# Two-layer macaron trunk with latent attention, short convolution and adaptive modulation

A Trainium2 kernel in Tile, and a series of changes to it. Each change is traced through the code, then its result is given.

The activations stay in SBUF as `x`, with features on partitions and the 256 positions along the free dimension. SP streams each weight chunk into a `raw` slot, ScalarE and VectorE split it into a float32r `hi` and a remainder `lo`, and `mm3` accumulates three TensorE products per tile in one of four two-bank `ps` slots. `ada` computes one modulation column per step on VectorE into `mods[l]`, in `ADA_ORDER`, spread over the FFN loops and layer 0's `mixer`; `prepare`, `scales` and `gate` read those columns. `rope` builds the cosine and sine rows on 128 partitions and regroups them through a DRAM tile into `tq` and `tk`. TensorE, SP and Pool keep program order throughout and VectorE and ScalarE keep it inside `ffn`; semaphores follow the traced reads and writes.

## The reference

~~~python
import jax, jax.numpy as jnp
from jax import lax
import numpy as np
D_MODEL = 1024
BATCH = 1
SEQ = 256
DEPTH = 2
MIX_WIDTH = D_MODEL
N_HEADS = 8
QK_NOPE_DIM = 64
QK_ROPE_DIM = 32
V_HEAD_DIM = 64
Q_LORA_RANK = 384
KV_LORA_RANK = 256
ATTN_WIDTH = N_HEADS * V_HEAD_DIM
ROPE_THETA = 10000.0
Q_BLOCK = 128
CONV_WIDTH = MIX_WIDTH - ATTN_WIDTH
CONV_GROUPS = 8
CONV_K = 3
PROJ_SPLITS = (Q_LORA_RANK, KV_LORA_RANK, QK_ROPE_DIM, CONV_WIDTH, CONV_WIDTH, CONV_WIDTH)
PROJ_WIDTH = sum(PROJ_SPLITS)
D_FF = 2816
FFN_RESIDUAL = 0.5
N_MOD = 9
EPS = 1e-6
kernel_name = "hybrid_mla_shortconv_macaron_adaln"
def rms_norm(x, g):
    xf = x.astype(jnp.float32)
    y = xf * lax.rsqrt(jnp.mean(xf * xf, axis=-1, keepdims=True) + EPS)
    return (y * g.astype(jnp.float32)).astype(x.dtype)
def modulate(h, shift, scale):
    return h * (1 + scale[:, None, :]) + shift[:, None, :]
def swiglu(h, w_gu, w_down):
    g, u = jnp.split(h @ w_gu, 2, axis=-1)
    return (jax.nn.silu(g) * u) @ w_down
def rope_tables(positions):
    inv_freq = 1.0 / (ROPE_THETA ** (jnp.arange(0, QK_ROPE_DIM, 2, dtype=jnp.float32) / QK_ROPE_DIM))
    ang = positions.astype(jnp.float32)[..., None] * inv_freq
    return jnp.cos(ang), jnp.sin(ang)
def apply_rope(x, cos, sin):
    x1, x2 = jnp.split(x.astype(jnp.float32), 2, axis=-1)
    c, s = cos[:, :, None, :], sin[:, :, None, :]
    return jnp.concatenate([x1 * c - x2 * s, x2 * c + x1 * s], axis=-1).astype(x.dtype)
def causal_attention(q, k, v):
    S = q.shape[1]
    scale = (QK_NOPE_DIM + QK_ROPE_DIM) ** -0.5
    outs = []
    for i in range(S // Q_BLOCK):
        kv_len = (i + 1) * Q_BLOCK
        qi = q[:, i * Q_BLOCK:kv_len]
        s = jnp.einsum('bqhd,bkhd->bhqk', qi, k[:, :kv_len]).astype(jnp.float32) * scale
        q_pos = i * Q_BLOCK + jnp.arange(Q_BLOCK)
        mask = jnp.arange(kv_len)[None, :] <= q_pos[:, None]
        p = jax.nn.softmax(jnp.where(mask, s, -jnp.inf), axis=-1)
        outs.append(jnp.einsum('bhqk,bkhd->bqhd', p.astype(v.dtype), v[:, :kv_len]))
    return jnp.concatenate(outs, axis=1)
def causal_short_conv(u, w):
    S = u.shape[1]
    up = jnp.pad(u, ((0, 0), (CONV_K - 1, 0), (0, 0)))
    y = w[0] * up[:, 0:S]
    for j in range(1, CONV_K):
        y = y + w[j] * up[:, j:j + S]
    return y
def hybrid_mixer(h, cos, sin, w_in, q_a_norm, w_uq, kv_a_norm, w_ukv, conv_w,
                 attn_out_norm, conv_out_norm, w_o):
    B, S, _ = h.shape
    proj = h @ w_in
    offs = np.cumsum(PROJ_SPLITS)[:-1].tolist()
    c_q, c_kv, k_pe, gate_b, gate_c, val = jnp.split(proj, offs, axis=-1)
    q = (rms_norm(c_q, q_a_norm) @ w_uq).reshape(B, S, N_HEADS, QK_NOPE_DIM + QK_ROPE_DIM)
    q_nope, q_pe = jnp.split(q, [QK_NOPE_DIM], axis=-1)
    q_pe = apply_rope(q_pe, cos, sin)
    kv = (rms_norm(c_kv, kv_a_norm) @ w_ukv).reshape(B, S, N_HEADS, QK_NOPE_DIM + V_HEAD_DIM)
    k_nope, v = jnp.split(kv, [QK_NOPE_DIM], axis=-1)
    k_pe = apply_rope(k_pe[:, :, None, :], cos, sin)
    q_full = jnp.concatenate([q_nope, q_pe], axis=-1)
    k_full = jnp.concatenate([k_nope, jnp.broadcast_to(k_pe, (B, S, N_HEADS, QK_ROPE_DIM))], axis=-1)
    attn = causal_attention(q_full, k_full, v).reshape(B, S, ATTN_WIDTH)
    conv = gate_b * causal_short_conv(gate_c * val, conv_w)
    merged = jnp.concatenate([rms_norm(attn, attn_out_norm), rms_norm(conv, conv_out_norm)], axis=-1)
    return merged @ w_o
def setup_inputs(seed: int = 0) -> dict:
    key = jax.random.key(seed)
    ks = iter(jax.random.split(key, 32))
    L, D = DEPTH, D_MODEL
    def nrm(shape, scale):
        return jax.random.normal(next(ks), shape, jnp.float32) * scale
    def gain(shape):
        return 1.0 + nrm(shape, 0.05)
    x = nrm((BATCH, SEQ, D), 1.0)
    c = nrm((BATCH, D), 1.0)
    offset = jax.random.randint(next(ks), (BATCH, 1), 0, 4096, dtype=jnp.int32)
    positions = offset + jnp.arange(SEQ, dtype=jnp.int32)[None, :]
    return {
        "x": x, "c": c, "positions": positions,
        "w_ada": nrm((L, D, N_MOD * D), 0.3 * D ** -0.5),
        "b_ada": nrm((L, N_MOD * D), 0.01),
        "ffn1_norm": gain((L, D)),
        "ffn1_w_gu": nrm((L, D, 2 * D_FF), D ** -0.5),
        "ffn1_w_down": nrm((L, D_FF, D), D_FF ** -0.5),
        "mix_norm": gain((L, D)),
        "w_in": nrm((L, D, PROJ_WIDTH), D ** -0.5),
        "q_a_norm": gain((L, Q_LORA_RANK)),
        "w_uq": nrm((L, Q_LORA_RANK, N_HEADS * (QK_NOPE_DIM + QK_ROPE_DIM)), Q_LORA_RANK ** -0.5),
        "kv_a_norm": gain((L, KV_LORA_RANK)),
        "w_ukv": nrm((L, KV_LORA_RANK, N_HEADS * (QK_NOPE_DIM + V_HEAD_DIM)), KV_LORA_RANK ** -0.5),
        "conv_w": nrm((L, CONV_K, CONV_WIDTH), CONV_K ** -0.5),
        "attn_out_norm": gain((L, ATTN_WIDTH)),
        "conv_out_norm": gain((L, CONV_WIDTH)),
        "w_o": nrm((L, MIX_WIDTH, D), MIX_WIDTH ** -0.5),
        "ffn2_norm": gain((L, D)),
        "ffn2_w_gu": nrm((L, D, 2 * D_FF), D ** -0.5),
        "ffn2_w_down": nrm((L, D_FF, D), D_FF ** -0.5),
        "final_norm": gain((D,)),
    }
def reference(x, c, positions, w_ada, b_ada, ffn1_norm, ffn1_w_gu, ffn1_w_down,
              mix_norm, w_in, q_a_norm, w_uq, kv_a_norm, w_ukv, conv_w,
              attn_out_norm, conv_out_norm, w_o, ffn2_norm, ffn2_w_gu, ffn2_w_down,
              final_norm):
    cos, sin = rope_tables(positions)
    c_act = jax.nn.silu(c)
    for l in range(DEPTH):
        mod = jnp.split(c_act @ w_ada[l] + b_ada[l], N_MOD, axis=-1)
        h = modulate(rms_norm(x, ffn1_norm[l]), mod[0], mod[1])
        x = x + FFN_RESIDUAL * (1 + mod[2])[:, None, :] * swiglu(h, ffn1_w_gu[l], ffn1_w_down[l])
        h = modulate(rms_norm(x, mix_norm[l]), mod[3], mod[4])
        y = hybrid_mixer(h, cos, sin, w_in[l], q_a_norm[l], w_uq[l], kv_a_norm[l], w_ukv[l],
                         conv_w[l], attn_out_norm[l], conv_out_norm[l], w_o[l])
        x = x + (1 + mod[5])[:, None, :] * y
        h = modulate(rms_norm(x, ffn2_norm[l]), mod[6], mod[7])
        x = x + FFN_RESIDUAL * (1 + mod[8])[:, None, :] * swiglu(h, ffn2_w_gu[l], ffn2_w_down[l])
    return rms_norm(x, final_norm)
_drawn_inputs = setup_inputs
def setup_inputs(seed=0):
    import zlib
    import numpy as np
    out = dict(_drawn_inputs(seed))
    spreads = {}
    factors = {'q_a_norm': 2.984, 'ffn2_norm': 2.702}
    for name, (base, spread) in spreads.items():
        noise = np.random.default_rng([zlib.crc32(name.encode()), seed]).standard_normal(out[name].shape)
        drawn = base * np.exp(spread * noise) if base else spread * noise
        out[name] = __import__('jax').numpy.asarray(drawn.astype(out[name].dtype))
    for name, factor in factors.items():
        out[name] = (out[name] * factor).astype(out[name].dtype)
    return out
~~~

## The kernel

This version passes the check below.

~~~python
import math
from contextlib import ExitStack
from fractions import Fraction
import numpy as np
import concourse.bass as bass
import concourse.tile as tile
from concourse import mybir
from concourse._compat import with_exitstack
F32 = mybir.dt.float32
F32R = mybir.dt.float32r
I32 = mybir.dt.int32
AF = mybir.ActivationFunctionType
ALU = mybir.AluOpType
AX = mybir.AxisListType
P = 128
L = 2
D = 1024
S = 256
KD = D // P
FF = 2816
NJ = FF // P
H = 8
QR = 384
KVR = 256
AW = 512
CW = 512
EPS = 1e-6
CH = 16 * P
NA = 72
SCALE = 96.0 ** -0.5
NEG = -1.0e30
ADA_ORDER = []
for _a, _b in ((1, 0), (2, None), (4, 3), (5, None), (7, 6), (8, None)):
    for _i in range(8):
        ADA_ORDER += [_a * 8 + _i] if _b is None else [_a * 8 + _i, _b * 8 + _i]
SM_L = NA + 8 * 3 + 3 + 2 + 12 + 4 + 4
C_MASK = 0
C_ID = 384
C_W = 512
O_FREQ = L * SM_L + 8
O_SGN = O_FREQ + 1
O_HPI = O_FREQ + 2
SM_W = O_FREQ + 3
INV_FREQ = [float.fromhex(v) for v in (
    "0x1.0000000000000p+0", "0x1.1feb340000000p-1", "0x1.43d1360000000p-2", "0x1.6c310e0000000p-3",
    "0x1.99999a0000000p-4", "0x1.ccab840000000p-5", "0x1.030dc60000000p-5", "0x1.235a720000000p-6",
    "0x1.47ae140000000p-7", "0x1.7089380000000p-8", "0x1.9e7c700000000p-9", "0x1.d22a500000000p-10",
    "0x1.0624de0000000p-10", "0x1.26d42c0000000p-11", "0x1.4b96c00000000p-12", "0x1.74eea60000000p-13")]
TWO_PI = 2 * Fraction("3.14159265358979323846264338327950288419716939937510582097494459")
MAGIC = 12582912.0
def _parts(value, lsbs):
    out = []
    rest = Fraction(value)
    for b in lsbs:
        q = Fraction(round(rest * 2 ** b), 2 ** b)
        out.append(float(q))
        rest -= q
    out.append(float(np.float32(float(rest))))
    return out
def _centred(value):
    v = Fraction(value)
    return v - round(v / TWO_PI) * TWO_PI
def _consts():
    c = np.zeros((P, C_W), np.float32)
    q = np.arange(P)[:, None]
    k = np.arange(P)[None, :]
    tri = np.where(k <= q, 0.0, NEG)
    c[:, 0:128] = tri
    c[:, 256:384] = tri
    c[:, C_ID:C_ID + P] = np.eye(P)
    return c
def _const_cols():
    r = np.arange(P)
    c = np.zeros((P, 3), np.float32)
    c[:, 0] = np.array(INV_FREQ, np.float32)[r // 8]
    c[:, 1] = -1.0
    c[:, 2] = np.float32(math.pi / 2)
    return c
@with_exitstack
def trunk(ctx: ExitStack, tc, x_d, c_d, pos_d, small_d, cst_d, ada_d, gu1_d, dn1_d, win_d, up_d, wo_d, gu2_d, dn2_d, out_d):
    nc = tc.nc
    one = ctx.enter_context(tc.tile_pool(name="one", bufs=1))
    wp = ctx.enter_context(tc.tile_pool(name="wp", bufs=3))
    wk = ctx.enter_context(tc.tile_pool(name="wk", bufs=2))
    drp = ctx.enter_context(tc.tile_pool(name="drp", bufs=1, space=bass.MemoryType.DRAM))
    psp = ctx.enter_context(tc.tile_pool(name="psp", bufs=4, space=bass.MemoryType.PSUM))
    ctx.enter_context(tc.manual_schedule(engines={mybir.EngineType.PE, mybir.EngineType.SP, mybir.EngineType.Pool}))
    uid = [0]
    def nm(s):
        uid[0] += 1
        return f"{s}_{uid[0]}"
    def f32(ap):
        return ap.bitcast(F32)
    def ps_tile():
        return psp.tile([P, 2, 512], F32, tag="ps", name=nm("ps"))
    def work(shape, tag, bufs=2, dt=F32):
        return wk.tile(shape, dt, tag=tag, name=nm(tag), bufs=bufs)
    x = one.tile([P, KD, S], F32, name="x")
    cb = one.tile([P, D], F32, name="cb")
    small = one.tile([P, SM_W], F32, name="small")
    cst = one.tile([P, C_W], F32, name="cst")
    uH = one.tile([P, KD, S + 2], F32R, name="uH")
    uL = one.tile([P, KD, S], F32R, name="uL")
    ones = one.tile([P, P], F32, name="ones")
    tq = one.tile([P, S], F32, name="tq")
    tk = one.tile([P, S], F32, name="tk")
    pi = one.tile([P, 32], I32, name="pi")
    nc.sync.dma_start(pi, pos_d)
    nc.sync.dma_start(small, small_d)
    nc.sync.dma_start(x[:, 0:4, :], x_d[:, 0:4, :])
    nc.sync.dma_start(x[:, 4:8, :], x_d[:, 4:8, :])
    nc.sync.dma_start(cb, c_d.partition_broadcast(P))
    nc.gpsimd.memset(ones, 1.0)
    nc.gpsimd.memset(tq[0:64, :], 1.0)
    def sm(l, off, n=1):
        return small[:, l * SM_L + off:l * SM_L + off + n]
    O_N = {0: NA, 1: NA + 8, 2: NA + 16}
    O_QN, O_KVN, O_CW, O_AN, O_CN = NA + 24, NA + 27, NA + 29, NA + 41, NA + 45
    mods = [one.tile([P, NA], F32, name=f"mod{l}") for l in range(L)]
    order = [(l, t) for l in range(L) for t in ADA_ORDER]
    ada_pos = [0]
    ada_tiles = []
    def ada_load(upto):
        while len(ada_tiles) < min(upto, len(order) // 2):
            c = len(ada_tiles)
            a = wk.tile([P, 2, D], F32, tag="ada", name=nm("ada"), bufs=2)
            nc.sync.dma_start(a.rearrange("p a b -> p (a b)"), ada_d[order[2 * c][0], c % (NA // 2)])
            ada_tiles.append(a)
    def ada(n):
        for _ in range(n):
            i = ada_pos[0]
            if i >= len(order):
                break
            ada_pos[0] += 1
            l, t = order[i]
            ada_load(i // 2 + 1)
            a = ada_tiles[i // 2][:, i % 2, :]
            nc.vector.tensor_tensor_reduce(out=a, in0=a, in1=cb, scale=1.0, scalar=sm(l, t),
                                           op0=ALU.mult, op1=ALU.add, accum_out=mods[l][:, t:t + 1])
        ada_load(ada_pos[0] // 2 + 1)
    stream = []
    for l in range(L):
        stream += [(gu1_d[l, j], CH, 2) for j in range(NJ)]
        stream += [(dn1_d[l, j], CH, 2) for j in range(11)]
        up = [(up_d[l, :, CH + 768 * q:CH + 768 * (q + 1)], 768, 1) for q in range(4)]
        wi = [(win_d[l, j], CH, 2) for j in range(9)]
        stream += wi[0:4] + [(up_d[l, :, 0:CH], CH, 2)] + up[0:1] + wi[4:6] + up[1:2] + wi[6:9] + up[2:4]
        stream += [(wo_d[l, j], CH, 2) for j in range(4)]
        stream += [(gu2_d[l, j], CH, 2) for j in range(NJ)]
        stream += [(dn2_d[l, j], CH, 2) for j in range(11)]
    raws = []
    parts = []
    done = set()
    taken = [0]
    def fetch(upto):
        while len(raws) < min(upto, len(stream)):
            raw = wp.tile([P, CH], F32, tag="raw", name=nm("raw"), bufs=3)
            nc.sync.dma_start(raw[:, :stream[len(raws)][1]], stream[len(raws)][0])
            raws.append(raw)
    def split_next(limit):
        i = len(parts)
        if i >= min(limit, len(stream)) or (i >= 3 and i - 3 not in done):
            return None
        fetch(i + 1)
        n, cuts = stream[i][1], stream[i][2]
        hi = wp.tile([P, CH], F32R, tag="hi", name=nm("hi"), bufs=3)
        lo = wp.tile([P, CH], F32R, tag="lo", name=nm("lo"), bufs=3)
        raw = raws[i]
        parts.append((hi, lo))
        c = n // cuts
        zs = [slice(q * c, (q + 1) * c) for q in range(cuts)]
        def sub(z):
            nc.vector.tensor_tensor(lo[:, z], raw[:, z], f32(hi[:, z]), ALU.subtract)
        def hi_():
            for z in zs:
                nc.scalar.activation(hi[:, z], raw[:, z], AF.Copy)
        return [hi_] + [lambda z=z: sub(z) for z in zs]
    def chunk(ahead=2):
        i = taken[0]
        taken[0] += 1
        while True:
            t = split_next(i + 1 + ahead)
            if t is None:
                break
            for f in t:
                f()
        assert len(parts) > i
        return parts[i]
    def finish(i=None):
        done.add(taken[0] - 1 if i is None else i)
    def mm3(dst, w, t, aH, aL, first, last, ext=0):
        hi, lo = w
        n = S + ext
        wh = hi[:, t * P:(t + 1) * P]
        wl = lo[:, t * P:(t + 1) * P]
        nc.tensor.matmul(dst[:, :n], wh, aH[:, :n], start=first, stop=False, skip_group_check=True)
        nc.tensor.matmul(dst[:, :S], wh, aL, start=False, stop=False, skip_group_check=True)
        nc.tensor.matmul(dst[:, :n], wl, aH[:, :n], start=False, stop=last, skip_group_check=True)
    class Stat:
        def __init__(self, n):
            self.acc = None
            self.n = n
        def add(self, src):
            if self.acc is None:
                self.acc = work([P, S], "acc", 2)
                nc.scalar.activation(self.acc, src, AF.Square)
            else:
                sq = work([P, S], "sq", 2)
                nc.scalar.activation(sq, src, AF.Square)
                nc.vector.tensor_tensor(self.acc, self.acc, sq, ALU.add)
        def rstd(self, tag, bufs=1, fill=None):
            ps = ps_tile()[:, 0, :S]
            nc.tensor.matmul(ps, ones, self.acc, start=True, stop=True)
            me = work([P, S], "rs_me", 1)
            nc.vector.tensor_scalar(me, ps, 1.0 / self.n, EPS, ALU.mult, ALU.add)
            y = work([P, S], "rs_y", 1)
            nc.scalar.activation(y, me, AF.Abs_reciprocal_sqrt)
            if fill is not None:
                fill()
            a = work([P, S], "rs_a", 1)
            nc.vector.scalar_tensor_tensor(a, y, -0.5, y, ALU.mult, ALU.mult)
            nc.vector.tensor_tensor(a, a, me, ALU.mult)
            r = work([P, S], tag, bufs)
            nc.vector.scalar_tensor_tensor(r, a, 1.5, y, ALU.add, ALU.mult)
            return r
    def split(dH, dL, src, scale=None):
        if scale is None:
            nc.scalar.activation(dH, src, AF.Copy)
            nc.vector.tensor_tensor(dL, src, f32(dH), ALU.subtract)
        else:
            nc.scalar.activation(dH, src, AF.Copy, scale=scale)
            nc.vector.scalar_tensor_tensor(dL, src, scale, f32(dH), ALU.mult, ALU.subtract)
    class Pre:
        def __init__(self, l, sub):
            self.l, self.sub = l, sub
            self.gs = work([P, 8], "gs", 2)
            self.stat = Stat(D)
        def shift(self, k, n=1):
            return mods[self.l][:, 3 * self.sub * 8 + k:3 * self.sub * 8 + k + n]
        def scales(self, k, n):
            m0 = (3 * self.sub + 1) * 8 + k
            nc.vector.scalar_tensor_tensor(self.gs[:, k:k + n], mods[self.l][:, m0:m0 + n], 1.0,
                                           sm(self.l, O_N[self.sub] + k, n), ALU.add, ALU.mult)
        def prepare(self):
            self.scales(0, KD)
            hcol = uH[:, :, S:S + 1].squeeze(2)
            lcol = uH[:, :, S + 1:S + 2].squeeze(2)
            nc.scalar.activation(hcol, self.shift(0, KD), AF.Copy)
            nc.vector.tensor_tensor(lcol, self.shift(0, KD), f32(hcol), ALU.subtract)
        def tile(self, k):
            split(uH[:, k, :S], uL[:, k, :], x[:, k, :], self.gs[:, k:k + 1])
            self.stat.add(x[:, k, :])
    def gate(l, sub, f):
        g = work([P, 8], "gate", 2)
        m0 = (3 * sub + 2) * 8
        nc.vector.tensor_scalar(g, mods[l][:, m0:m0 + 8], 1.0, f, ALU.add, ALU.mult)
        return g
    def ffn(l, sub, pre, nxt, n_gu, n_dn, first=False):
        with tc.manual_schedule(engines={mybir.EngineType.DVE, mybir.EngineType.Activation}):
            ffn_body(l, sub, pre, nxt, n_gu, n_dn, first)
    def run(fs):
        for f in fs or []:
            f()
    def ffn_body(l, sub, pre, nxt, n_gu, n_dn, first):
        def start(j, pg, pu, r):
            sg = work([P, S], "sg", 2)
            if first:
                nc.scalar.activation(sg, pg, AF.Silu)
                return lambda: nc.vector.tensor_tensor(sg, pu, sg, ALU.mult), sg
            b = work([P, 2], "gb", 2)
            nc.vector.tensor_reduce(b, pg[:, :, S:S + 2], AX.X, ALU.add)
            g2 = work([P, 2, S], "g2", 2)
            nc.vector.tensor_tensor(g2, pg[:, :, :S], r.unsqueeze(1).to_broadcast([P, 2, S]), ALU.mult)
            nc.scalar.activation(sg, g2[:, 0, :], AF.Silu, bias=b[:, 0:1])
            return (lambda: nc.vector.scalar_tensor_tensor(sg, g2[:, 1, :], b[:, 1:2], sg, ALU.add, ALU.mult)), sg
        def hi_act(j, sg):
            nc.scalar.activation(aH[:, j, :], sg, AF.Copy)
        def lo_act(j, sg):
            nc.vector.tensor_tensor(aL[:, j, :], sg, f32(aH[:, j, :]), ALU.subtract)
        def evac(e, n_ada, sp):
            sp = sp or [None, None, None]
            if sp[0]:
                sp[0]()
            if e is None:
                ada(n_ada)
                run([f for f in sp[1:] if f])
                return
            mul, sg = start(*e)
            ada(n_ada)
            run(sp[1:2] if sp[1] else [])
            mul()
            hi_act(e[0], sg)
            run(sp[2:3] if sp[2] else [])
            lo_act(e[0], sg)
        j0 = 0
        todo = []
        if first:
            ro = rope()
            run(ro[:12])
            ro = ro[12:]
            xr = one.tile([P, NJ, S], F32, tag="aL", name=nm("xr"))
            for k in range(KD):
                pre.stat.add(x[:, k, :])
            nc.scalar.activation(cb, cb, AF.Silu)
            ada_load(1)
            fetch(1)
            r = pre.stat.rstd("r", fill=lambda: ada(1))
            pts = [ps_tile() for _ in range(4)]
            ada(1)
            for k in range(KD):
                nc.vector.tensor_tensor(xr[:, k, :], x[:, k, :], r, ALU.mult)
                pre.scales(k, 1)
                hf = work([P, S], "sg", 2)
                nc.vector.tensor_scalar(hf, xr[:, k, :], pre.gs[:, k:k + 1], pre.shift(k), ALU.mult, ALU.add)
                nc.scalar.activation(uH[:, k, :S], hf, AF.Copy)
                sp = split_next(k + 1)
                sp[0]()
                if k + 1 < KD:
                    ada_load(k + 2)
                    fetch(k + 2)
                    ada(1)
                nc.vector.tensor_tensor(uL[:, k, :], hf, f32(uH[:, k, :S]), ALU.subtract)
                run(sp[1:2])
                if k + 1 < KD:
                    ada(1)
                run(sp[2:])
                run(ro[:5])
                ro = ro[5:]
                w = chunk(0)
                for j in range(8):
                    for h in range(2):
                        mm3(pts[j // 2][:, h, (j % 2) * S:(j % 2 + 1) * S], w, 2 * j + h, uH[:, k, :], uL[:, k, :],
                            k == 0 and j % 2 == 0, k == KD - 1)
                finish()
            nc.sync.dma_start(cst, cst_d)
            j0 = 8
        aH = one.tile([P, NJ, S], F32R, tag="aH", name=nm("aH"))
        aL = one.tile([P, NJ, S], F32R, tag="aL", name=nm("aL"))
        if first:
            run(ro)
            run(split_next(taken[0] + 1))
            run(split_next(taken[0] + 2))
            for j in range(8):
                z = slice((j % 2) * S, (j % 2 + 1) * S)
                todo.append((j, pts[j // 2][:, 0, z], pts[j // 2][:, 1, z], None))
        r = None
        ada0 = ada_pos[0]
        for j in range(j0, NJ):
            w = chunk(0)
            fetch(taken[0] + 3)
            pt = ps_tile()
            for k in range(KD):
                for h in range(2):
                    mm3(pt[:, h, :], w, 2 * k + h, uH[:, k, :], uL[:, k, :], k == 0, k == KD - 1, 0 if first else 2)
            while len(todo) > 1:
                evac(todo.pop(0), 0, None)
            n = ada0 + n_gu * (j - j0 + 1) // (NJ - j0) - ada_pos[0]
            sp = split_next(taken[0] + 2)
            evac(todo.pop(0) if todo else None, n, sp)
            finish()
            if r is None and not first:
                r = pre.stat.rstd("r")
            todo.append((j, pt[:, 0, :S], pt[:, 1, :S], None) if first else (j, pt, None, r))
        ada0 = ada_pos[0]
        for m in range(KD):
            ps = ps_tile()[:, 0, :S]
            for k in range(NJ):
                t = m * NJ + k
                if t % 16 == 0:
                    w = chunk(0)
                    fetch(taken[0] + 3)
                    n = ada0 + n_dn * (t // 16 + 1) // 11 - ada_pos[0]
                    if todo:
                        evac(todo.pop(0), n, split_next(taken[0] + 2))
                    else:
                        run(split_next(taken[0] + 2))
                        ada(n)
                    if t == 0:
                        g = gate(l, sub, 0.5)
                        if nxt is not None:
                            nxt.prepare()
                mm3(ps, w, t % 16, aH[:, k, :], aL[:, k, :], k == 0, k == NJ - 1)
                if t % 16 == 15:
                    finish()
            nc.vector.scalar_tensor_tensor(x[:, m, :], ps, g[:, m:m + 1], x[:, m, :], ALU.mult, ALU.add)
            if nxt is not None:
                nxt.tile(m)
            else:
                fin.add(x[:, m, :])
    def mixer(l, pre, nxt):
        mf = one.tile([P, NJ, S], F32, tag="aH", name=nm("mf"))
        mr = one.tile([P, NJ, S], F32R, tag="aL", name=nm("mr"))
        ckv, cq, kp, conv, V, K = mf[:, 0:2], mf[:, 2:5], mf[:, 0], mf[:, 5:9], mf[:, 9:13], mf[:, 13:21]
        attn = mf[:, 0:4]
        ckvH, ckvL, cqH, cqL = mr[:, 0:2], mr[:, 2:4], mr[:, 4:7], mr[:, 7:10]
        atH, atL, cvH, cvL = mr[:, 0:4], mr[:, 10:14], mr[:, 14:18], mr[:, 18:22]
        Vv = V.rearrange("p a b -> p (a b)")
        ident = cst[:, C_ID:C_ID + P]
        st = {"r": None, "n": 0}
        def proj2():
            w = chunk()
            pt = ps_tile()
            for i in range(2):
                for k in range(KD):
                    mm3(pt[:, i, :], w, i * KD + k, uH[:, k, :], uL[:, k, :], k == 0, k == KD - 1, 2)
            finish()
            if st["r"] is None:
                st["r"] = pre.stat.rstd("r")
            b = work([P, 2], "pb", 4)
            nc.vector.tensor_reduce(b, pt[:, :, S:S + 2], AX.X, ALU.add)
            g2 = work([P, 2, S], "g2", 2)
            nc.vector.tensor_tensor(g2, pt[:, :, :S], st["r"].unsqueeze(1).to_broadcast([P, 2, S]), ALU.mult)
            return [(g2[:, i, :], b[:, i:i + 1]) for i in range(2)]
        def plain(dst, gb):
            nc.scalar.activation(dst, gb[0], AF.Identity, bias=gb[1])
        skv, sq_, scv, sat = Stat(KVR), Stat(QR), Stat(CW), Stat(AW)
        part = {}
        def conv_in(gb):
            i, s = divmod(st["n"], 3)
            st["n"] += 1
            if s == 0:
                part["c"] = work([P, S], "cc", 3)
                plain(part["c"], gb)
            elif s == 1:
                cp = work([P, S + 2], "cpad", 2)
                nc.gpsimd.memset(cp[:, 0:2], 0.0)
                nc.vector.scalar_tensor_tensor(cp[:, 2:], gb[0], gb[1], part["c"], ALU.add, ALU.mult)
                wc = [sm(l, O_CW + 4 * q + i) for q in range(3)]
                y = work([P, S], "cy", 2)
                nc.scalar.activation(y, cp[:, 0:S], AF.Copy, scale=wc[0])
                nc.vector.scalar_tensor_tensor(y, cp[:, 1:S + 1], wc[1], y, ALU.mult, ALU.add)
                nc.vector.scalar_tensor_tensor(y, cp[:, 2:S + 2], wc[2], y, ALU.mult, ALU.add)
                part["y"] = y
            else:
                nc.vector.scalar_tensor_tensor(conv[:, i, :], gb[0], gb[1], part["y"], ALU.add, ALU.mult)
                scv.add(conv[:, i, :])
        def conv2():
            for gb in proj2():
                conv_in(gb)
            if l == 0:
                ada(2)
        def cq_in(i, gb):
            plain(cq[:, i, :], gb)
            sq_.add(cq[:, i, :])
            split(cqH[:, i, :], cqL[:, i, :], cq[:, i, :], sm(l, O_QN + i))
        for i, gb in enumerate(proj2()):
            plain(ckv[:, i, :], gb)
            skv.add(ckv[:, i, :])
        for i, gb in enumerate(proj2()):
            cq_in(i, gb)
        rkv = skv.rstd("rh", 2)
        gb = proj2()
        cq_in(2, gb[0])
        kp = work([P, S], "cv", 2)
        plain(kp, gb[1])
        kt = work([P, S], "cy", 2)
        nc.vector.tensor_tensor(kt[64:128, :], kp[0:64, :], tk[0:64, :], ALU.mult)
        nc.vector.tensor_tensor(kp[64:128, :], kp[64:128, :], tk[64:128, :], ALU.mult)
        nc.vector.tensor_tensor(kt[64:128, :], kt[64:128, :], kp[64:128, :], ALU.add)
        for i in range(2):
            n = work([P, S], "nt", 2)
            nc.vector.scalar_tensor_tensor(n, ckv[:, i, :], sm(l, O_KVN + i), rkv, ALU.mult, ALU.mult)
            split(ckvH[:, i, :], ckvL[:, i, :], n)
        nc.scalar.activation(K[64:128, :, :], kt[64:128, :].unsqueeze(1).to_broadcast([64, H, S]), AF.Copy)
        conv2()
        rq = sq_.rstd("rh", 2)
        tqr = work([P, S], "tqr", 1)
        nc.vector.tensor_tensor(tqr, tq, rq, ALU.mult)
        wu = chunk()
        pn = ps_tile()
        for i in range(4):
            dst = pn[:, i // 2, (i % 2) * S:(i % 2 + 1) * S]
            for k in range(2):
                mm3(dst, wu, 2 * i + k, ckvH[:, k, :], ckvL[:, k, :], k == 0, k == 1)
        for e in range(2):
            nc.scalar.activation(K[0:64, e::2, :], pn[64 * e:64 * e + 64].rearrange("p a (b s) -> p (a b) s", s=S), AF.Copy)
        pv = ps_tile()
        for tb in range(2):
            z = slice(tb * P, (tb + 1) * P)
            for k in range(2):
                vs = slice(1024 + k * 512, 1024 + (k + 1) * 512)
                nc.tensor.matmul(pv[:, tb, :], ckvH[:, k, z], wu[0][:, vs], start=(k == 0), stop=False)
                nc.tensor.matmul(pv[:, tb, :], ckvH[:, k, z], wu[1][:, vs], start=False, stop=False)
                nc.tensor.matmul(pv[:, tb, :], ckvL[:, k, z], wu[0][:, vs], start=False, stop=(k == 1))
        finish()
        nc.scalar.activation(Vv, pv.rearrange("p a b -> p (a b)"), AF.Copy)
        hd = [dict() for _ in range(H)]
        wq = [None]
        SL = (slice(0, 128), slice(128, 384))
        def q_part(h):
            if h % 2 == 0:
                wq[0] = (chunk(), taken[0] - 1)
            d = hd[h]
            d["ps"] = ps_tile()
            q = d["ps"][:, 1, :]
            for k in range(3):
                mm3(q, wq[0][0], (h % 2) * 3 + k, cqH[:, k, :], cqL[:, k, :], k == 0, k == 2)
            if h % 2 == 1:
                finish(wq[0][1])
            d["q"] = work([P, S], "qh", 2)
            nc.vector.tensor_tensor(d["q"], q[:, :S], tqr, ALU.mult)
        def s_part(h):
            d = hd[h]
            sc, q = d["ps"][:, 0, :], d["q"]
            nc.tensor.matmul(sc[:, SL[0]], q[:, 0:128], K[:, h, 0:128], start=True, stop=True)
            nc.tensor.matmul(sc[:, SL[1]], q[:, 128:256], K[:, h, :], start=True, stop=True, skip_group_check=True)
            e = d["e"] = work([P, 384], "e", 3)
            mx = work([P, 2], "mx", 2)
            ls = work([P, 2], "ls", 2)
            for b in range(2):
                nc.vector.tensor_tensor_reduce(out=e[:, SL[b]], in0=sc[:, SL[b]], in1=cst[:, C_MASK:C_MASK + 384][:, SL[b]],
                                               scale=SCALE, scalar=-3.0e38, op0=ALU.add, op1=ALU.max,
                                               accum_out=mx[:, b:b + 1])
            nc.vector.tensor_scalar(mx, mx, -1.0, None, ALU.mult)
            for b in range(2):
                nc.scalar.activation(e[:, SL[b]], e[:, SL[b]], AF.Exp, bias=mx[:, b:b + 1], accum_out=ls[:, b:b + 1])
            nc.vector.reciprocal(ls, ls)
            for b in range(2):
                nc.vector.tensor_scalar(e[:, SL[b]], e[:, SL[b]], ls[:, b:b + 1], None, ALU.mult)
        def t_part(h):
            d = hd[h]
            pt = d["ps"][:, 1, :]
            for b in range(3):
                nc.tensor.transpose(pt[:, b * P:(b + 1) * P], d["e"][:, b * P:(b + 1) * P], ident)
            d["pT"] = work([P, 384], "pT", 2)
            nc.scalar.activation(d["pT"], pt[:, 0:384], AF.Copy)
        def av_part(h):
            d = hd[h]
            o = (h % 2) * 64
            av = d["ps"][o:o + 64, 0, :]
            pT = d["pT"]
            nc.tensor.matmul(av[:, 0:256], Vv[:, h * 64:(h + 1) * 64], pT[:, 0:256], start=True, stop=False,
                             skip_group_check=True)
            nc.tensor.matmul(av[:, 128:256], Vv[:, 512 + h * 64:512 + (h + 1) * 64], pT[:, 256:384], start=False,
                             stop=True, skip_group_check=True)
            nc.scalar.activation(attn[o:o + 64, h // 2, :], av[:, :S], AF.Copy)
            if h % 2 == 1:
                sat.add(attn[:, h // 2, :])
        def head_norm(r_, src, off, dH, dL):
            for i in range(4):
                n = work([P, S], "nt", 2)
                nc.vector.scalar_tensor_tensor(n, src[:, i, :], sm(l, off + i), r_, ALU.mult, ALU.mult)
                split(dH[:, i, :], dL[:, i, :], n)
        acc = []
        wo = {}
        def wo_part(half, m, zH, zL):
            if not acc:
                acc.extend([ps_tile(), ps_tile()])
            if m % 4 == 0:
                wo["w"] = chunk()
            dst = acc[m // 4][:, (m % 4) // 2, (m % 2) * S:(m % 2 + 1) * S]
            for k in range(4):
                mm3(dst, wo["w"], (m % 4) * 4 + k, zH[:, k, :], zL[:, k, :],
                    half == 0 and k == 0 and m % 2 == 0, half == 1 and k == 3)
            if m % 4 == 3:
                finish()
            if half == 1 and m % 2 == 1:
                for q in (m - 1, m):
                    dst = acc[q // 4][:, (q % 4) // 2, (q % 2) * S:(q % 2 + 1) * S]
                    nc.vector.scalar_tensor_tensor(x[:, q, :], dst, g[:, q:q + 1], x[:, q, :], ALU.mult, ALU.add)
                    nxt.tile(q)
        q_part(0)
        conv2()
        s_part(0)
        q_part(1)
        conv2()
        t_part(0)
        s_part(1)
        q_part(2)
        av_part(0)
        conv2()
        t_part(1)
        s_part(2)
        q_part(3)
        av_part(1)
        conv2()
        conv2()
        t_part(2)
        s_part(3)
        q_part(4)
        av_part(2)
        s_part(4)
        q_part(5)
        t_part(3)
        rcv = scv.rstd("rh", 2)
        head_norm(rcv, conv, O_CN, cvH, cvL)
        s_part(5)
        av_part(3)
        q_part(6)
        t_part(4)
        s_part(6)
        av_part(4)
        q_part(7)
        t_part(5)
        s_part(7)
        av_part(5)
        g = gate(l, 1, 1.0)
        nxt.prepare()
        wo_part(0, 0, cvH, cvL)
        wo_part(0, 1, cvH, cvL)
        t_part(6)
        wo_part(0, 2, cvH, cvL)
        av_part(6)
        t_part(7)
        wo_part(0, 3, cvH, cvL)
        av_part(7)
        for m in range(4, KD):
            wo_part(0, m, cvH, cvL)
            if m == 5:
                rat = sat.rstd("rh", 2)
        head_norm(rat, attn, O_AN, atH, atL)
        for m in range(KD):
            wo_part(1, m, atH, atL)
    def rope():
        ops = []
        def do(f, *a):
            ops.append(lambda: f(*a))
        ts = nc.vector.tensor_scalar
        stt = nc.vector.scalar_tensor_tensor
        def w(tag, bufs):
            return one.tile([P, 32], F32, name=nm("ro"))
        ang = w("cc", 3)
        do(nc.vector.tensor_copy, ang, pi)
        do(ts, ang, ang, small[:, O_FREQ:O_FREQ + 1], None, ALU.mult)
        def rnd(dst, src, f):
            do(ts, dst, src, f, MAGIC, ALU.mult, ALU.add)
            do(ts, dst, dst, MAGIC, None, ALU.subtract)
        def fma(dst, a, f, b):
            do(stt, dst, a, f, b, ALU.mult, ALU.add)
        k, n, r, tot = w("cc", 3), w("cv", 2), w("cv", 2), w("cy", 2)
        pp = _parts(TWO_PI, (9, 20))
        inv2pi = float(np.float32(float(1 / TWO_PI)))
        for i, e in enumerate((20, 9)):
            rnd(n, ang, 2.0 ** -e)
            fma(ang, n, -(2.0 ** e), ang)
            c = _centred(2 ** e)
            cp = _parts(c, (9, 20))
            rnd(k, n, float(np.float32(float(c / TWO_PI))))
            dst = tot if i == 0 else r
            do(ts, dst, n, cp[0], None, ALU.mult)
            fma(dst, k, -pp[0], dst)
            for q in range(1, 3):
                fma(dst, n, cp[q], dst)
                fma(dst, k, -pp[q], dst)
        do(nc.vector.tensor_tensor, tot, tot, r, ALU.add)
        qq = _parts(TWO_PI, (12, 27))
        def red(v):
            rnd(k, v, inv2pi)
            for q in qq:
                fma(v, k, -q, v)
        red(ang)
        do(nc.vector.tensor_tensor, tot, tot, ang, ALU.add)
        red(tot)
        do(ts, tot, tot, 3.1415925, -3.1415925, ALU.min, ALU.max)
        do(stt, ang, tot, -1.0, tot, ALU.mult, ALU.max)
        tr = one.tile([P, 3, 32], F32, name="tr")
        sc = drp.tile([3, P, 32], F32, name="sc")
        ops.append(lambda: nc.scalar.activation(tr[:, 0, :], ang, AF.Sin, bias=small[:, O_HPI:O_HPI + 1], scale=-1.0))
        ops.append(lambda: nc.scalar.activation(tr[:, 1, :], tot, AF.Sin, scale=small[:, O_SGN:O_SGN + 1]))
        ops.append(lambda: nc.scalar.activation(tr[:, 2, :], tot, AF.Sin))
        def spread():
            nc.gpsimd.dma_start(sc.rearrange("c p i -> p c i"), tr)
            v = sc.rearrange("c (f b) i -> c f (b i)", b=8)
            for q, t in enumerate((0, 0, 1, 2)):
                nc.gpsimd.dma_start(tq[64 + 16 * q:80 + 16 * q, :], v[t])
            for q, t in enumerate((1, 2, 1, 2, 0, 0, 0, 0)):
                nc.gpsimd.dma_start(tk[16 * q:16 * q + 16, :], v[t])
        ops.append(spread)
        return ops
    fin = Stat(D)
    pre = Pre(0, 0)
    for l in range(L):
        p1, p2 = Pre(l, 1), Pre(l, 2)
        if l == 0:
            ffn(l, 0, pre, p1, 24, 15, first=True)
        else:
            ffn(l, 0, pre, p1, 21, 17)
        mixer(l, p1, p2)
        pre = Pre(l + 1, 0) if l + 1 < L else None
        if l == 0:
            ffn(l, 2, p2, pre, 23, 17)
        else:
            ffn(l, 2, p2, pre, 0, 0)
    r = fin.rstd("r")
    for m in range(KD):
        y = work([P, S], "cc", 3)
        nc.vector.scalar_tensor_tensor(y, x[:, m, :], small[:, L * SM_L + m:L * SM_L + m + 1], r, ALU.mult, ALU.mult)
        nc.sync.dma_start(out_d[:, m, :], y)
def _tiles(w):
    k, m = w.shape[-2:]
    w = w.reshape(w.shape[:-2] + (k // P, P, m // P, P))
    return np.swapaxes(w, -3, -2)
def _layout(a):
    g = {}
    g["x"] = np.ascontiguousarray(a["x"][0].T.reshape(KD, P, S).transpose(1, 0, 2))
    g["c"] = np.ascontiguousarray(a["c"][0])
    g["pos"] = np.ascontiguousarray(np.broadcast_to(a["positions"][0].reshape(8, 32), (16, 8, 32)).reshape(P, 32))
    cols = []
    for l in range(L):
        for name in ("b_ada", "ffn1_norm", "mix_norm", "ffn2_norm", "q_a_norm", "kv_a_norm"):
            cols.append(a[name][l].reshape(-1, P).T)
        for j in range(3):
            cols.append(a["conv_w"][l, j].reshape(-1, P).T)
        for name in ("attn_out_norm", "conv_out_norm"):
            cols.append(a[name][l].reshape(-1, P).T)
    cols.append(a["final_norm"].reshape(-1, P).T)
    cols.append(_const_cols())
    g["small"] = np.ascontiguousarray(np.concatenate(cols, axis=1))
    g["cst"] = _consts()
    wt = a["w_ada"].transpose(0, 2, 1).reshape(L, NA, P, D)[:, ADA_ORDER]
    g["ada"] = np.ascontiguousarray(wt.reshape(L, NA // 2, 2, P, D).transpose(0, 1, 3, 2, 4).reshape(L, NA // 2, P, 2 * D))
    for f in (1, 2):
        t = _tiles(a[f"ffn{f}_w_gu"]).reshape(L, KD, 2, NJ, P, P)
        w = t.transpose(0, 3, 4, 1, 2, 5).reshape(L, NJ, P, CH)
        if f == 1:
            head = w[0, :8].reshape(8, P, 8, 2, P).transpose(2, 1, 0, 3, 4).reshape(1, 8, P, CH)
            w = np.concatenate([np.concatenate([head, w[:1, 8:]], axis=1), w[1:]], axis=0)
        g[f"gu{f}"] = np.ascontiguousarray(w)
        t = _tiles(a[f"ffn{f}_w_down"]).transpose(0, 2, 1, 3, 4).reshape(L, 11, 16, P, P)
        g[f"dn{f}"] = np.ascontiguousarray(t.transpose(0, 1, 3, 2, 4).reshape(L, 11, P, CH))
    w = a["w_in"]
    kv, kpe, q = w[:, :, QR:QR + KVR], w[:, :, QR + KVR:QR + KVR + 32], w[:, :, :QR]
    sw = np.concatenate([kpe[:, :, 16:], kpe[:, :, :16]], axis=2)
    parts = [kv, q, sw, sw, kpe, kpe]
    o = QR + KVR + 32
    for i in range(4):
        for s in (1, 2, 0):
            parts.append(w[:, :, o + s * CW + i * P:o + s * CW + (i + 1) * P])
    t = _tiles(np.concatenate(parts, axis=2))
    t = t.transpose(0, 2, 1, 3, 4).reshape(L, 9, 16, P, P)
    g["win"] = np.ascontiguousarray(t.transpose(0, 1, 3, 2, 4).reshape(L, 9, P, CH))
    uk = a["w_ukv"].reshape(L, 2, P, H, 128)
    nope = uk[..., :64].reshape(L, 2, P, 4, P).transpose(0, 2, 3, 1, 4).reshape(L, P, 1024)
    v = uk[..., 64:].reshape(L, 2, P, 512).transpose(0, 2, 1, 3).reshape(L, P, 1024)
    uq = a["w_uq"].reshape(L, 3, P, H, 96)
    uq = np.concatenate([uq, uq[..., 80:96], uq[..., 64:80]], axis=-1)
    uq = uq.transpose(0, 2, 3, 1, 4).reshape(L, P, 24 * P)
    g["up"] = np.ascontiguousarray(np.concatenate([nope, v, uq], axis=2))
    t = _tiles(a["w_o"]).reshape(L, 2, 4, KD, P, P)[:, ::-1]
    t = t.transpose(0, 1, 3, 2, 4, 5).reshape(L, 4, 16, P, P)
    g["wo"] = np.ascontiguousarray(t.transpose(0, 1, 3, 2, 4).reshape(L, 4, P, CH))
    return g
_INS = ("x", "c", "pos", "small", "cst", "ada", "gu1", "dn1", "win", "up", "wo", "gu2", "dn2")
def kernel(**inputs):
    import concourse.bacc as bacc
    from concourse.bass_utils import run_bass_kernel_spmd
    g = _layout({k: np.asarray(v) for k, v in inputs.items()})
    nc = bacc.Bacc("TRN2", target_bir_lowering=False, num_devices=1)
    arrays, args = {}, []
    for name in _INS:
        arrays[f"in_{name}"] = g[name]
        args.append(nc.dram_tensor(f"in_{name}", g[name].shape, mybir.dt.from_np(g[name].dtype), kind="ExternalInput").ap())
    out = nc.dram_tensor("out_0", (P, KD, S), F32, kind="ExternalOutput").ap()
    with tile.TileContext(nc) as tc:
        trunk(tc, *args, out)
    r = run_bass_kernel_spmd(nc, [arrays], core_ids=[0])
    y = r.results[0]["out_0"]
    return np.ascontiguousarray(y.transpose(1, 0, 2).reshape(D, S).T)[None]
~~~

## The check

Each version is built for the chip and then run in the instruction-level simulator with its race detector on. The run must end, and the outputs must be finite and agree with the reference within bounds. A version can fail by a data race (a PSUM bank conflict among them), a semaphore race, a deadlock, NaN or inf, wrong values, a read of memory that it has not written, or a refusal by the build. The simulator fills memory that was never written with NaN and refuses most reads of bytes that still belong to an earlier tile. Tile gives a tile its slot at its first write; tiles of one tag take their slots in the order in which the code first writes them, while other ready work may be reordered; a deadlock over slots is found when the kernel is built.

## Change 1, to the kernel above

~~~diff
--- before.py
+++ after.py
@@ -40,7 +40,8 @@
 O_FREQ = L * SM_L + 8
 O_SGN = O_FREQ + 1
 O_HPI = O_FREQ + 2
-SM_W = O_FREQ + 3
+O_EPS = O_FREQ + 3
+SM_W = O_FREQ + 4
 INV_FREQ = [float.fromhex(v) for v in (
     "0x1.0000000000000p+0", "0x1.1feb340000000p-1", "0x1.43d1360000000p-2", "0x1.6c310e0000000p-3",
     "0x1.99999a0000000p-4", "0x1.ccab840000000p-5", "0x1.030dc60000000p-5", "0x1.235a720000000p-6",
@@ -71,10 +72,11 @@
     return c
 def _const_cols():
     r = np.arange(P)
-    c = np.zeros((P, 3), np.float32)
+    c = np.zeros((P, 4), np.float32)
     c[:, 0] = np.array(INV_FREQ, np.float32)[r // 8]
     c[:, 1] = -1.0
     c[:, 2] = np.float32(math.pi / 2)
+    c[:, 3] = EPS
     return c
 @with_exitstack
 def trunk(ctx: ExitStack, tc, x_d, c_d, pos_d, small_d, cst_d, ada_d, gu1_d, dn1_d, win_d, up_d, wo_d, gu2_d, dn2_d, out_d):
@@ -84,7 +86,7 @@
     wk = ctx.enter_context(tc.tile_pool(name="wk", bufs=2))
     drp = ctx.enter_context(tc.tile_pool(name="drp", bufs=1, space=bass.MemoryType.DRAM))
     psp = ctx.enter_context(tc.tile_pool(name="psp", bufs=4, space=bass.MemoryType.PSUM))
-    ctx.enter_context(tc.manual_schedule(engines={mybir.EngineType.PE, mybir.EngineType.SP, mybir.EngineType.Pool}))
+    ctx.enter_context(tc.manual_schedule(engines={mybir.EngineType.PE, mybir.EngineType.SP, mybir.EngineType.Pool, mybir.EngineType.DVE, mybir.EngineType.Activation}))
     uid = [0]
     def nm(s):
         uid[0] += 1
@@ -185,6 +187,7 @@
             for f in t:
                 f()
         assert len(parts) > i
+        fetch(min(i + 4, len(parts) + 3))
         return parts[i]
     def finish(i=None):
         done.add(taken[0] - 1 if i is None else i)
@@ -211,10 +214,10 @@
         def rstd(self, tag, bufs=1, fill=None):
             ps = ps_tile()[:, 0, :S]
             nc.tensor.matmul(ps, ones, self.acc, start=True, stop=True)
+            y = work([P, S], "rs_y", 1)
+            nc.scalar.activation(y, ps, AF.Abs_reciprocal_sqrt, scale=1.0 / self.n, bias=small[:, O_EPS:O_EPS + 1])
             me = work([P, S], "rs_me", 1)
             nc.vector.tensor_scalar(me, ps, 1.0 / self.n, EPS, ALU.mult, ALU.add)
-            y = work([P, S], "rs_y", 1)
-            nc.scalar.activation(y, me, AF.Abs_reciprocal_sqrt)
             if fill is not None:
                 fill()
             a = work([P, S], "rs_a", 1)
@@ -223,6 +226,8 @@
             r = work([P, S], tag, bufs)
             nc.vector.scalar_tensor_tensor(r, a, 1.5, y, ALU.add, ALU.mult)
             return r
+    def warm(src, func):
+        nc.scalar.activation(work([P, 1], "warm", 2), src, func)
     def split(dH, dL, src, scale=None):
         if scale is None:
             nc.scalar.activation(dH, src, AF.Copy)
@@ -256,7 +261,7 @@
         nc.vector.tensor_scalar(g, mods[l][:, m0:m0 + 8], 1.0, f, ALU.add, ALU.mult)
         return g
     def ffn(l, sub, pre, nxt, n_gu, n_dn, first=False):
-        with tc.manual_schedule(engines={mybir.EngineType.DVE, mybir.EngineType.Activation}):
+        if True:
             ffn_body(l, sub, pre, nxt, n_gu, n_dn, first)
     def run(fs):
         for f in fs or []:
@@ -437,8 +442,6 @@
         def conv2():
             for gb in proj2():
                 conv_in(gb)
-            if l == 0:
-                ada(2)
         def cq_in(i, gb):
             plain(cq[:, i, :], gb)
             sq_.add(cq[:, i, :])
~~~

The change puts DVE and Activation in program order throughout, feeds `Abs_reciprocal_sqrt` from PSUM with an `O_EPS` bias column, prefetches in `chunk`, adds an uncalled `warm`, and drops `ada(2)` from `conv2`. Two things are to be checked: whether every `psp`, `wk` and `wp` slot is released by work ordered before its next first write, and whether `ada` writes each `mods` column before `prepare` or `gate` reads it.

Each `ps_tile()` is `[P, 2, 512]` in F32, two banks; the Trainium skill's PSUM page gives eight, so `bufs=4` fills them. In `mixer` one peak is `rcv = scv.rstd("rh", 2)`: heads 3, 4 and 5 hold three slots, its `ps` takes one, and heads 0 to 2 have ended in `av_part`. In `wk`, `e` has three slots and `s_part(7)` follows `t_part(4)`. The new `fetch` stops at raw `len(parts) + 2` at the latest, whose slot held raw `len(parts) - 1`, already split; `hi` and `lo` wait on `done`. Releases precede reuse in program order except in the first FFN at `j` = 8, where PE writes `pt` before the `evac` calls that free `pts`; those calls need nothing from `pt`, so in-order engines form no circle.

Layer 0's first FFN issues 2 + 14 + 24 + 15 = 55 `ada` steps, and `mixer` now adds none. There `gate(l, 1, 1.0)` reads columns 40 to 47, written by steps 40 to 47 (counted from 0). Next, `nxt.prepare()` calls `self.scales(0, KD)`, which reads columns 56 to 63 of `mods[0]`. Steps 48 to 54 wrote 56, 48, 57, 49, 58, 50 and 59. Columns 60 to 63 get their steps only in the following `ffn`, later in DVE order, so this read takes memory that nothing has written.

Verdict: it reads memory that it has not written, or goes out of bounds.

Result: the version read memory that it had not written, or went out of bounds.

~~~text
RuntimeError: Attempt to read data for sbuf tensor mod0_88 (id: 16) accessed memory that's partially uninitialized
~~~

## Change 2, to the kernel above

~~~diff
--- before.py
+++ after.py
@@ -324,8 +324,8 @@
                 if k + 1 < KD:
                     ada(1)
                 run(sp[2:])
-                run(ro[:5])
-                ro = ro[5:]
+                run(ro[:4])
+                ro = ro[4:]
                 w = chunk(0)
                 for j in range(8):
                     for h in range(2):
~~~

The change issues four `rope()` operations instead of five in each of the eight iterations of the first FFN's `k` loop. Two things are to be checked: whether every entry of `ro`, `spread` included, is issued before `mixer` reads `tq` and `tk`, and whether each rope operation still follows its producers in the DVE and Activation order around the `split_next` and `ada` work.

`rope()` appends 42 entries: 2 for the angle, 2 × 11 for the split of the angle, 1 sum, 5 for `red(ang)`, 1 sum, 5 for `red(tot)`, the clamp, the absolute value, three `AF.Sin` activations and `spread`. `run(ro[:12])` issues entries 0 to 11 and leaves 30. Eight iterations of four give room for 32, so `k` = 6 issues entries 36 to 39 and `k` = 7 issues 40 and 41, `spread` being 41. The later `run(ro)` finds an empty list. `mixer` is traced after this FFN, so its reads of `tk` and `tq` come after the DMAs that write them.

`run` takes entries from the front, so list order is kept. The clamp of `tot` (36) and the absolute value into `ang` (37) are on DVE ahead of the three activations that read them. The `split_next` and `ada` calls between groups touch `raw`, `hi`, `lo`, the `ada` tiles, `cb` and `mods`, none of which rope uses, and `small`, which both sides read and neither writes; rope's `one` tiles take no `wk` or `wp` slot. No producer moves behind its reader and no slot gains a holder.

Verdict: it passes the check.

Result: the version passed the check.

## Change 3, to the kernel above

~~~diff
--- before.py
+++ after.py
@@ -296,19 +296,19 @@
         todo = []
         if first:
             ro = rope()
-            run(ro[:12])
-            ro = ro[12:]
+            run(ro[:16])
+            ro = ro[16:]
             xr = one.tile([P, NJ, S], F32, tag="aL", name=nm("xr"))
             for k in range(KD):
                 pre.stat.add(x[:, k, :])
-            nc.scalar.activation(cb, cb, AF.Silu)
             ada_load(1)
             fetch(1)
-            r = pre.stat.rstd("r", fill=lambda: ada(1))
-            pts = [ps_tile() for _ in range(4)]
-            ada(1)
+            r = pre.stat.rstd("r")
             for k in range(KD):
                 nc.vector.tensor_tensor(xr[:, k, :], x[:, k, :], r, ALU.mult)
+            pts = [ps_tile() for _ in range(4)]
+            ada(2)
+            for k in range(KD):
                 pre.scales(k, 1)
                 hf = work([P, S], "sg", 2)
                 nc.vector.tensor_scalar(hf, xr[:, k, :], pre.gs[:, k:k + 1], pre.shift(k), ALU.mult, ALU.add)
~~~

The change issues sixteen rope operations up front, moves the `xr` multiplies into their own loop, merges two `ada(1)` calls into `ada(2)` after it, and removes the `AF.Silu` activation on `cb`. Two things are to be checked: whether the `mods[0]` columns that `pre.scales` and `pre.shift` read at each `k` are written by then, and whether `cb` holds the vector that the reference multiplies by `w_ada`.

`ada(2)` before the second loop runs steps 0 and 1 of `ADA_ORDER`, columns 8 and 0 of `mods[0]`. At each `k` the loop reads column 8 + `k` through `pre.scales(k, 1)` and column `k` through `pre.shift(k)`, which need 2`k` + 2 steps. Each iteration below 7 adds two steps after its reads, so exactly that many are issued when iteration `k` begins. Every column is written in time. The rope list still drains too: 16 of 42 up front, then room for 40.

`_layout` sends `a["c"][0]` unchanged, and `nc.sync.dma_start(cb, c_d.partition_broadcast(P))` puts that raw `c` in every partition. In each partition `ada` multiplies it by a column of `w_ada`, sums the products and adds the `b_ada` entry. The reference multiplies `c_act = jax.nn.silu(c)`, and the deleted activation was the only line applying silu to `cb`.

All 144 columns therefore hold `c @ w_ada + b_ada`. The error vector is c − silu(c) = −silu(−c), which for normal `c` is as large as silu(c) itself. With weights of scale 0.3/32 each shift, scale and gate is off by about 0.18 rms, beside factors near 1, so the output is wrong.

Verdict: it gives wrong values.

Result: the version gave wrong values.

~~~text
output 0 (1, 256, 1024): relative error 7.737e-01 (under 2e-2 is asked for); farthest at (0, 229, 149): -2.665619134902954 for 1.8667948246002197
~~~

## Change 4, to the kernel above

~~~diff
--- before.py
+++ after.py
@@ -672,7 +672,7 @@
     for l in range(L):
         p1, p2 = Pre(l, 1), Pre(l, 2)
         if l == 0:
-            ffn(l, 0, pre, p1, 24, 15, first=True)
+            ffn(l, 0, pre, p1, 22, 17, first=True)
         else:
             ffn(l, 0, pre, p1, 21, 17)
         mixer(l, p1, p2)
~~~

The change moves two `ada` steps of layer 0's first FFN from its gate/up loop to its down-projection loop, leaving their sum at 39. Two things are to be checked: whether all `mods[0]` scale and shift columns that `nxt.prepare()` reads at `t == 0` are written by then, and whether the running `ada` count still covers the columns that `p2.prepare()` reads inside `mixer`.

The calls before the head loop and the loop itself issue 2 + 14 = 16 `ada` steps, and the gate/up loop adds 22 over its 14 trips, giving 38. At `t == 0` the down loop computes 38 + 17 * 1 // 11 − 38 = 1, so 39 steps, numbered 0 to 38, precede `gate` and `nxt.prepare()`. Steps 24 to 39 alternate columns 32 + i and 24 + i: step 38 writes column 39 and step 39 writes column 31.

`gate` reads columns 16 to 23 and `self.scales(0, KD)` reads 32 to 39, all written. Next, `nc.scalar.activation(hcol, self.shift(0, KD), AF.Copy)` reads columns 24 to 31 of `mods[0]`. Column 31 has no earlier writer: step 39 is issued at `t` = 16, where the target is 38 + 17 * 2 // 11 = 41. That write follows the read in program order, so the activation reads one column of memory that nothing has filled.

For `p2.prepare()`, 38 + 17 = 55 steps end this FFN and six `conv2()` calls add 12, making 67 against the 64 needed. That place holds, and execution meets the read at `t == 0` before it.

Verdict: it reads memory that it has not written, or goes out of bounds.

Result: the version read memory that it had not written, or went out of bounds.

~~~text
RuntimeError: Attempt to read data for sbuf tensor mod0_88 (id: 16) accessed memory that's partially uninitialized
~~~

## Change 5, to the kernel above

~~~diff
--- before.py
+++ after.py
@@ -72,8 +72,8 @@
 def _const_cols():
     r = np.arange(P)
     c = np.zeros((P, 3), np.float32)
-    c[:, 0] = np.array(INV_FREQ, np.float32)[r // 8]
-    c[:, 1] = -1.0
+    c[:, 0] = np.array(INV_FREQ, np.float32)[r % 16]
+    c[:, 1] = np.where(r % 32 < 16, -1.0, 1.0)
     c[:, 2] = np.float32(math.pi / 2)
     return c
 @with_exitstack
~~~

The change makes `_const_cols` index `INV_FREQ` by `r % 16` instead of `r // 8`, and makes the `O_SGN` column alternate in sign by blocks of 16 partitions instead of being -1 throughout. Two things are to be checked: whether each partition's frequency matches the `pos` layout and the `(f b)` regrouping in `spread`, and whether `tr[:, 1, :]` carries the sign that `tq` and `tk` need.

In `_layout`, `pos` broadcasts `(8, 32)` to `(16, 8, 32)`, so partition r = 8f + b holds position block b. `spread` views `sc` as `"c (f b) i -> c f (b i)"` with `b=8`, so row f of each table is built from partitions 8f to 8f + 7 and must carry one frequency, f. The new index is (8f + b) % 16 = 8(f % 2) + b. Row 0 uses frequency 0 for block 0, frequency 1 for block 1 and frequency 7 for block 7; only 8 of 128 partitions agree. At position 32, counted from 0, the first angle is multiplied by 0.5623 instead of 1, so query–key phases no longer depend on distance alone.

`tr[:, 1, :]` is `AF.Sin` with `scale=small[:, O_SGN:O_SGN + 1]`, and `tq` and `tk` use it as minus sine beside x2, for every f. Partitions with r % 32 ≥ 16 are rows f = 2, 3, 6, 7, 10, 11, 14 and 15; these now hold plus sine. Their first half becomes x1·cos + x2·sin, which is a second fault.

The frequency enters first, in rope's second operation. Both layers' rotary scores, and so the attention output, are wrong.

Verdict: it gives wrong values.

Result: the version gave wrong values.

~~~text
output 0 (1, 256, 1024): relative error 7.716e-01 (under 2e-2 is asked for); farthest at (0, 98, 903): -0.8255217671394348 for 3.8874776363372803
~~~
